# A change to a kernel

A Trainium2 kernel in raw Bass. Each change is traced through the code before it is run; then its result is given, and at the end why.

## The inputs

From the reference program:

~~~python
D_MODEL = 1024
BATCH = 1
SEQ = 256
DEPTH = 1
NSA_HEADS = 8
NSA_KV_GROUPS = 2
NSA_HPG = NSA_HEADS // NSA_KV_GROUPS
NSA_HEAD_DIM = 64
CMP_BLOCK = 32
CMP_STRIDE = 16
CMP_HIDDEN = 256
SLC_BLOCK = 64
SLC_COUNT = 16
WINDOW = 512
Q_BLOCK = 128
ROPE_THETA = 500000.0
ROPE_DIM = NSA_HEAD_DIM // 4
RET_HEADS = 4
RET_HEAD_DIM = 128
RET_CHUNK = 128
RET_ROT_BASE = 10000.0
MLP_HIDDEN = 4 * D_MODEL
NORM_EPS = 1e-6
NEG = -1e30
BIG = 1e30
NSA_Q_W = NSA_HEADS * NSA_HEAD_DIM
NSA_KV_W = NSA_KV_GROUPS * NSA_HEAD_DIM
RET_W = RET_HEADS * RET_HEAD_DIM
IN_SIZES = (NSA_Q_W, NSA_KV_W, NSA_KV_W, NSA_KV_W, NSA_KV_W, NSA_KV_W, NSA_KV_W, 3 * NSA_HEADS,
            RET_W, RET_W, RET_W, RET_W, D_MODEL, D_MODEL)
IN_WIDTH = sum(IN_SIZES)
MEM_LEN = 256
EPS = 1e-6
CHUNK = 64
SSD_D_INNER = D_MODEL
SSD_HEAD_DIM = 64
SSD_HEADS = SSD_D_INNER // SSD_HEAD_DIM
SSD_GROUPS = 2
SSD_STATE = 128
SSD_CONV = 4
SSD_CONV_CH = SSD_D_INNER + 2 * SSD_GROUPS * SSD_STATE
DT_MIN = 1e-3
def setup_inputs(seed=0):
    out = dict(first_inputs(seed))
    for name, value in second_inputs(seed + 1).items():
        if name != "x":
            out[name + "_2"] = value
    return out
def setup_inputs(seed=0):
    import zlib
    import numpy as np
    out = dict(_drawn_inputs(seed))
    spreads = {}
    factors = {'norm_mix': 2.808,
     'cmp_pos_k': 8.0,
     'cmp_pos_v': 2.811,
     'norm_mix_2': 2.838,
     'ssd_conv_b_2': 4.543,
     'ssd_norm_2': 5.445,
     'gla_b_a_2': 8.0,
     'gla_norm_2': 8.0,
     'norm_xattn_2': 8.0,
     'norm_mem_2': 8.0,
     'norm_ffn_2': 12.1,
     'norm_final_2': 8.011,
     'ssd_D_2': 8.0}
    for name, (base, spread) in spreads.items():
        noise = np.random.default_rng([zlib.crc32(name.encode()), seed]).standard_normal(out[name].shape)
        drawn = base * np.exp(spread * noise) if base else spread * noise
        out[name] = __import__('jax').numpy.asarray(drawn.astype(out[name].dtype))
    for name, factor in factors.items():
        out[name] = (out[name] * factor).astype(out[name].dtype)
    return out
~~~

## The kernel

This version passes the check below. Parts that the changes do not touch are left out, as marked.

~~~python
import math
from collections import deque, namedtuple
from contextlib import ExitStack
import numpy as np
import concourse.bass as bass
import concourse.mybir as mybir
F32 = mybir.dt.float32
F32R = mybir.dt.float32r
I32 = mybir.dt.int32
ALU = mybir.AluOpType
ACT = mybir.ActivationFunctionType
AX = mybir.AxisListType
P = 128
D = 1024
EPS = 1e-6
NEG = -1e30
RAW = 4
PARTS = 5
TILE = 1024
ROOM = 28100
NEVER = 1 << 30
CONSTS = dict(upper=128, after=128, causal=128, cmask=30, crow=2, inv=72, keep=256, strips=32, own=8, decay=1024)
COLS = dict(norm_mix=8, norm_mlp=8, norm_mix_2=8, ssd_norm_2=8, gla_norm_2=2, norm_xattn_2=8, norm_mem_2=8,
            norm_ffn_2=8, conv_w=48, conv_b=12, gla_b=4, pe_k=16, pe_v=16)
# ... lines 25 to 34 stand in the diff
    "y_sq", "y_sum", "y_rstd", "y_out", "yT_gain", "yT_hi", "yT", "la", "la_min", "la_ln", "bcum", "bexp", "qt", "kt",
    "klast", "khexp", "kh", "dec", "e2", "r", "o_sum", "o_rstd", "o_out", "oT2_hi", "oT2",
    "px_max", "px", "mk_hi", "mk_lo", "mv_hi", "qx_hi", "pxT_hi", "ox_hi", "last_row", "last_sum", "out_act", "out_rows",
)
Group = namedtuple("Group", "bank at use")
class Tile:
    def __init__(self, i, srcs, k, n, raw, h, l, load):
        self.i, self.srcs, self.k, self.n = i, srcs, k, n
        self.raw, self.h, self.l = raw, h, l
        self.slot, self.load = i % RAW, load
        self.release = None
def offsets(sizes):
    at, out = 0, {}
# ... lines 48 to 59 left out
        self.tensor, self.at = tensor, at
# ... lines 61 to 64 left out
def build(nc, a, out):
    with ExitStack() as ctx:
        def sbuf(name, shape, dt=F32):
            return ctx.enter_context(nc.sbuf_tensor(name, shape, dt))
        raws, parts = sbuf("raws", [P, RAW, TILE]), sbuf("parts", [P, PARTS, 2, TILE], F32R)
        consts, cols = sbuf("consts", [P, offsets(CONSTS)[1]]), sbuf("cols", [P, offsets(COLS)[1]])
        rows, posi = sbuf("rows", [P, offsets(ROWS)[1]]), sbuf("posi", [P, 2], I32)
        x, big = sbuf("x", [P, 2, D]), sbuf("big", [P, 2, D])
        w2k, w2v, wa2 = sbuf("w2k", [P, 2, 2, 64]), sbuf("w2v", [P, 2, 64]), sbuf("wa2", [80, 512])
        ident_, junk, half, ssq = sbuf("ident", [P, P]), sbuf("junk", [P, D]), sbuf("half", [P, 16]), sbuf("ssq", [P, 256])
        rows_rstd = sbuf("rows_rstd", [P, 256])
        final_col = sbuf("final_col", [P, 16])
        ident = ident_[:, :]
# ... lines 78 to 80 left out
        psum = ctx.enter_context(nc.psum_tensor("ps", [P, 8, 512], F32))
        s = {n: ctx.enter_context(nc.semaphore("s_" + n)) for n in SEMS}
        landed = [ctx.enter_context(nc.semaphore(f"s_landed{i}")) for i in range(RAW)]
        taken = [ctx.enter_context(nc.semaphore(f"s_taken{b}")) for b in range(8)]
# ... lines 85 to 88 left out
        const, col, row = table(consts, CONSTS), table(cols, COLS), table(rows, ROWS)
        early = offsets(CONSTS)[0]["decay"][0]
        upper, after = const("upper"), const("after")
# ... lines 92 to 102 left out
        xT = pair(0, 8)
# ... lines 104 to 108 left out
        rstd = [[v[:, t:t + 1] for t in range(2)] for v in rstd2]
        zsums = [[stat(1) for _ in range(2)] for _ in range(2)]
        zsq, zboth, zrstd = ([stat(1) for _ in range(2)] for _ in range(3))
        mlp_rstd, x_scale, x_minus = stat(2), stat(2), stat(2)
        gain2 = final_col[:, 8:16]
# ... lines 114 to 120 left out
        qkv = r1.take(2 * 1560).rearrange("p (t n) -> p t n", t=2)
# ... lines 122 to 130 left out
        sig1, w1k = chunks(sig1_all, 16), sig1_all.rearrange("p (j n) -> p j n", j=16)
# ... lines 132 to 152 left out
        w1v = f32(4096, 4096).rearrange("p (j n) -> p j n", j=16)
        rqT, rkT = (chunks(r1.take(1024), 4) for _ in range(2))
        RS = chunks(rqk_all[:, 0:1536], 4)
        decay = chunks(const("decay"), 4)
# ... lines 157 to 185 left out
        X = r2.take(2048).rearrange("p (t n) -> p t n", t=2)
# ... lines 187 to 206 left out
        mem = zs_all.rearrange("p (t n) -> p t n", t=2)
# ... lines 208 to 219 left out
        dst_of = {MIX: xT, MLP: xT, MIX2: xT, MEM: memT, XATTN: xT, FFN: xT}
        BLOCKS = [(t, q) for q in range(2) for t in range(2)]
        where = {}
# ... lines 223 to 225 left out
        def tensor(e):
            count, uses, fifo, seen = 0, [0] * 8, deque(range(8)), {}
            def need(sem, n):
                if seen.get(id(sem), 0) < n:
                    seen[id(sem)] = n
                    e.wait_ge(sem, n)
            def out_of(*names):
                for name in names:
                    need(taken[where[name].bank], where[name].use)
# ... lines 235 to 256 left out
            def weight(src, k, n, paired=False):
# ... lines 258 to 265 left out
                load = 16 * len(srcs) + (tiles[i - RAW].load if i >= RAW else 0)
# ... lines 267 to 273 left out
            def fm(name, w, c0, cn, hT, ready, first=0, paired=False):
                K = w.shape[0] // P
                for q0 in range(256 * first, cn, 256):
                    nb = min(256, cn - q0)
                    own = [weight(w[k0 * P:(k0 + 4) * P, c0 + q0:c0 + q0 + nb], 4, nb, paired) for k0 in range(0, K, 4)]
                    b = bank()
                    for c in range(0, nb, P):
                        ps = psum[:, b, 2 * c:2 * c + 256]
                        for k in range(K):
                            t = own[k // 4]
                            need(s["lo"], t.i + 1)
                            ready(k)
                            wh, wl = (v[:, k % 4, c:c + P] for v in (t.h, t.l))
                            e.matmul(ps, wh, hT[0][:, k, :], start=k == 0, stop=False)
                            e.matmul(ps, wh, hT[1][:, k, :], start=False, stop=False)
                            last = e.matmul(ps, wl, hT[0][:, k, :], start=False, stop=k == K - 1)
                            if c + P >= nb and k % 4 == 3 and k < K - 1:
                                t.release = done(last)
                        if c + P < nb:
                            yield
                    ends(last, (name, q0 // 256), b)
                    own[-1].release = count
                    yield
            def tm(name, w, c0, cn, hT, ready, ahead=False, first=0, depths=None):
                K = w.shape[0] // P
                depths = depths or [2] * (K // 2)
                for b0 in range(512 * first, cn, 512):
                    nb = min(512, cn - b0)
                    own = [bank(), bank()]
                    tile_at = lambda k0, deep: weight(w[k0 * P:(k0 + deep) * P, c0 + b0:c0 + b0 + nb], deep, nb)
                    asked = None
                    k0 = 0
                    for deep, next_deep in zip(depths, depths[1:] + [0]):
                        w_ = asked or tile_at(k0, deep)
                        asked = None
                        need(s["lo"], w_.i + 1)
                        for t in range(2):
                            ps, tok = psum[:, own[t], 0:nb], slice(t * P, t * P + P)
                            for k in range(k0, k0 + deep):
                                ready(k, t)
                                wh, wl = w_.h[:, k - k0, :], w_.l[:, k - k0, :]
                                e.matmul(ps, hT[0][:, k, tok], wh, start=k == 0, stop=False)
                                e.matmul(ps, hT[0][:, k, tok], wl, start=False, stop=False)
                                last = e.matmul(ps, hT[1][:, k, tok], wh, start=False, stop=k == K - 1)
                            if not next_deep:
                                ends(last, (name, b0 // 512, t), own[t])
                        w_.release = done(last) if next_deep else count
                        k0 += deep
                        if ahead and next_deep:
                            asked = tile_at(k0, next_deep)
                        yield
            fill = iter(())
# ... lines 326 to 348 left out
            def chain(*gens):
                for g in gens:
                    yield from g
            def run(*gens):
                for _ in chain(fill, *gens):
                    pass
            def turn(name, ins):
                b = bank()
                need(s["ident"], 16)
                for i, v in enumerate(ins):
                    last = e.transpose(psum[0:v.shape[1], b, i * P:(i + 1) * P], v, ident)
                ends(last, name, b)
            def turn_x(u, t, q):
                turn(("turn", u, t, q), [x[:, t, 512 * q + P * j:512 * q + P * j + P] for j in range(4)])
            def turn_mem(t, q):
                need(s["mem"], 16)
                turn(("turn", MEM, t, q), [mem[:, t, 512 * q + P * j:512 * q + P * j + P] for j in range(4)])
            def spread_rstd(n, u):
                b = bank()
                need(s["spread"], n)
                for t in range(2):
                    last = e.transpose(psum[:, b, t * P:t * P + P], rows_rstd[:, t * P:t * P + P], ident)
                ends(last, ("spread", u), b)
            def lead(first, hT, ready):
                own = [bank() for _ in first]
                for k0 in (0, 4):
                    for (name, q, w, c0), b in zip(first, own):
                        w_ = weight(w[k0 * P:(k0 + 4) * P, c0 + 256 * q:c0 + 256 * q + 256], 4, 256)
# ... lines 377 to 391 left out
            def after_residual(u, name, first):
                units = lead(first, xT, x_ready(u))
                for t in range(2):
                    out_of((name, 1, t))
                    turn_x(u, t, 1)
                    next(units)
                for _ in units:
                    pass
            def residual(u, name, gen):
                for n, _ in enumerate(gen):
                    if n == 5:
                        where["tail", u] = Group(None, count, None)
                    if n == 4:
                        for t in range(2):
# ... lines 406 to 412 stand in the diff
                zeros = junk[:, 0:P]
# ... lines 414 to 437 stand in the diff
            for t in range(2):
                turn(("qT", t), [two_heads(t, 2 * c) for c in range(4)])
            def hidden(i, w1, name):
                b = bank()
                need(s["win_end"], 2)
                need(s["windows"], i + 1)
                need(s[name], 64)
# ... lines 445 to 449 left out
            def hidden_T(i):
                b = bank()
                out_of(("hid", i))
                need(s["consts"], 16)
# ... lines 454 to 457 left out
            turn("kT", [two_heads(t, at) for at in (KS, KW) for t in range(2)])
            need(s["again"], 1)
            turn(("win", 0), [two_heads(t, KC + i) for i in range(2) for t in range(2)])
            step()
            turn(("win", 1), [two_heads(t, VC + i) for i in range(2) for t in range(2)])
            step()
            hidden(0, w1k, "w1k")
            step()
            hidden(1, w1v, "w1v")
# ... lines 467 to 472 left out
            need(s["w2k"], 32)
            ends(group(psum[:, b, 0:30], [(w2k[:, c, :, :].rearrange("p r d -> p (r d)"), hid[0][:, c, :])
# ... lines 475 to 478 left out
            need(s["w2v"], 16)
            ends(group(psum[0:120, b, 0:64], [(hid[1][:, c, :], w2v[:, c, :]) for c in range(2)]), "vc", b)
# ... lines 481 to 649 left out
            fill = chain(tm("z", w2, 0, 1024, xT, x_ready(MIX2)), fm("gq", w2, 2576, 512, xT, x_ready(MIX2)),
# ... lines 651 to 750 left out
            for t in range(2):
                b = bank()
                c0, c1 = 2 * t * 64, 2 * t * 64 + 64
# ... lines 754 to 793 left out
            fill = chain(fm("mk", wkv, 0, D, memT, x_ready(MEM)), tm("mv", wkv, D, D, memT, x_ready(MEM)))
# ... lines 795 to 846 left out
        def scalar(e):
# ... lines 848 to 854 left out
            def round_tile():
                nonlocal hi
                t = tiles[hi]
                e.wait_ge(landed[t.slot], t.load)
                if gives_back(hi):
                    e.wait_ge(s["pe"], gives_back(hi))
                e.activation(t.h, t.raw, ACT.Copy).then_inc(s["hi"], 1)
                hi += 1
# ... lines 863 to 880 left out
            def emptied(inst, name):
                inst.then_inc(taken[where[name].bank], 1)
            def out_of(name):
                e.wait_ge(taken[where[name].bank], where[name].use)
            def copy_out(dst, src, name, f=ACT.Copy, scale=None):
                full(name)
                emptied(e.activation(dst, src, f, scale=scaled(*scale) if scale else 1.0), name)
            nsum = 0
            def sum_of(v, t, q, u):
                nonlocal nsum
                if nsum >= 2:
                    e.wait_ge(s["sumsq"], nsum - 1)
                h = 512 * (nsum % 2)
                nsum += 1
                e.activation(junk[:, h:h + 512], v[:, t, 512 * q:512 * q + 512], ACT.Square, accum_out=sums[sq_of[u]][t][q],
                             scale=1 / 32).then_inc(s["sumsq"], 1)
            def rounds(u, q, eager=False, ts=(0, 1)):
                for t in ts:
                    name = ("turn", u, t, q)
                    if not eager or (t and u == XATTN):
                        full(name)
                    out_of(name)
                    e.activation(dst_of[u][0][:, 4 * q:4 * q + 4, t * P:t * P + P],
                                 chunks(big[:, t, 512 * q:512 * q + 512], 4), ACT.Copy).then_inc(s["xT_hi"], 1)
            def mixed(u, sig):
                for q in range(4):
                    full((("second", u), q))
                    e.wait_ge(s["mix"], 4 * u + q + 1)
                    e.activation(mixT[u][0][:, 2 * q:2 * q + 2, :], sig[:, 8 + 2 * q:10 + 2 * q, :], ACT.Copy).then_inc(s["mix_hi"], 1)
            def residual(name, u):
                for q in range(2):
# ... lines 912 to 916 left out
                    if u != "final":
                        rounds(u, q, q == 1)
                        if q:
                            until(where["turn", u, 1, 1].at + 1)
                        for t in range(2):
                            sum_of(x, t, q, u)
            def gates(sig, name):
                for q in range(8):
                    yield where[name, q].at + 2
# ... lines 926 to 957 stand in the diff
                    v = psum[:, where["qkv", blk, t].bank, :]
                    if blk == 0:
                        o = heads[:, t, 0:8, :].rearrange("p (h g) d -> p g h d", g=2)
                        v = v.rearrange("p (g h d) -> p g h d", g=2, d=64)
                    elif blk == 1:
                        o = qkv[:, t, 64 * KC:64 * KW].rearrange("p (n c) -> p n c", c=192)[:, :, 0:P]
                        v = v.rearrange("p (n c) -> p n c", c=P)
                    else:
                        o, v = qkv[:, t, 64 * KW:64 * NG + 24], v[:, 0:280]
                    copy_out(o, v, ("qkv", blk, t), scale=(MIX, t))
# ... lines 968 to 973 left out
            def tm_out(dst, name, blocks, u, f=ACT.Copy):
                for blk in range(blocks):
                    for t in range(2):
# ... lines 977 to 979 left out
                        e.activation(dst[:, t, 512 * blk:512 * blk + 512], psum[:, g.bank, :], f,
                                     scale=scaled(u, t)).then_inc(taken[g.bank], 1)
            def projections():
                yield from tm_out(rq, "rq", 1, MIX)
                yield from tm_out(rk, "rk", 1, MIX)
                yield from tm_out(rg, "rg", 1, MIX, ACT.Silu)
                yield from tm_out(rv, "rv", 1, MIX)
            put_behind(projections())
            for i in range(2):
                full(("win", i))
                A, T = (halves(v) for v in (win_a[i], psum[:, where["win", i].bank, :]))
                step(e.activation(A[0:64, :, :], T[0:64, :, 0::2], ACT.Copy))
                step(e.activation(A[64:P, 0, :], T[64:P, 1, 1::2], ACT.Copy))
                emptied(e.activation(A[64:P, 1, :], T[64:P, 0, 1::2], ACT.Copy), ("win", i))
# ... lines 994 to 997 left out
            e.dma_start(consts[:, early:], a["consts"][:, early:]).then_inc(s["decay"], 16)
            for t in range(2):
                out_of(("qkv", 2, t))
# ... lines 1001 to 1026 left out
            def scores(p):
# ... lines 1028 to 1034 left out
                for g in range(2):
                    S = halves(psum[:, where["S", p, g].bank, 0:2 * nk])
                    for br in range(2):
                        n = 2 * g + br
                        inst = e.activation(probs_of(p)[:, g, br, :], S[:, br, :], ACT.Exp, bias=nmax[:, p, n:n + 1],
                                            scale=0.125, accum_out=psums[:, p, n:n + 1])
# ... lines 1041 to 1056 left out
            for p in range(8):
# ... lines 1058 to 1068 left out
                if p in (5, 7):
                    t = (p - 5) // 2
                    full(("retT", t))
                    e.activation(retT[0][:, :, t * P:t * P + P], chunks(psum[:, where["retT", t].bank, :], 4),
                                 ACT.Copy).then_inc(s["retT_hi"], 1)
                if p % 4 == 3:
                    t = p // 4
                    full(("O", t))
                    e.activation(nsaT[0][:, :, t * P:t * P + P], chunks(psum[:, where["O", t].bank, :], 4),
                                 ACT.Copy).then_inc(s["oT_hi"], 1)
# ... lines 1079 to 1084 left out
            def up(q):
# ... lines 1086 to 1092 left out
                e.activation(ups[q % 4][0], r, ACT.Copy).then_inc(s["up_hi"], 1)
# ... lines 1094 to 1096 left out
            for q in range(2):
                for t in range(2):
                    e.wait_ge(s["z"], 2 * q + t + 1)
                    c = slice(512 * q, 512 * q + 512)
                    e.activation(z_squares[:, t, c], z[:, t, c], ACT.Square, accum_out=zsums[t][q], scale=1 / 32).then_inc(s["zsq"], 1)
# ... lines 1102 to 1105 left out
            def conv_in(q):
                full(("cv", q))
                out_of(("cv", q))
                for i in (2 * q, 2 * q + 1):
                    e.activation(cv[:, i, :], craw[:, i, 0:256], ACT.Identity, scale=cw[:, i, 0:1],
                                 bias=col("conv_b")[:, i:i + 1]).then_inc(s["conv_in"], 1)
# ... lines 1112 to 1121 left out
            for t in range(2):
                e.wait_ge(s["zrstd"], t + 1)
                e.activation(x[:, t, :], z[:, t, :], ACT.Copy, scale=rstd[sq_of[MIX2]][t]).then_inc(s["y"], 1)
            conv_in(2)
            e.wait_ge(s["rows"], 80)
# ... lines 1127 to 1148 left out
            e.activation(cs, psum[:, where["cs"].bank, 0:256], ACT.Copy).then_inc(s["cs_hi"], 1)
# ... lines 1150 to 1152 left out
            def seg(q):
# ... lines 1154 to 1169 left out
                for t in range(2):
                    out_of(("seg", q, 1))
                    e.activation(E(t, q), E(t, q), ACT.Exp, scale=-1.0).then_inc(s["decays"], 1)
# ... lines 1173 to 1180 left out
            def y_out(t, g):
                full(("yT", t, g))
                e.wait_ge(s["yT_gain"], 2 * g + t + 1)
                e.activation(yT[0][:, 4 * g:4 * g + 4, t * P:t * P + P], chunks(xs[:, t, 512 * g:512 * g + 512], 4),
                             ACT.Copy).then_inc(s["yT_hi"], 1)
# ... lines 1186 to 1203 left out
            e.activation(tmpg, bcum, ACT.Exp, scale=1 / 16).then_inc(s["bexp"], 1)
            e.activation(kt_, bcum, ACT.Exp, scale=-1 / 16).then_inc(s["bexp"], 1)
            until(where["la", 1].at + 5)
            e.wait_ge(s["klast"], 1)
            e.activation(kh, kh, ACT.Exp, scale=1 / 16).then_inc(s["khexp"], 1)
            e.activation(dec.unsqueeze(2), bcum.rearrange("p h (c n) -> p (h c) n", c=4)[:, :, 63:64], ACT.Exp,
                         scale=1 / 16).then_inc(s["dec"], 1)
# ... lines 1211 to 1216 left out
            e.dma_start(mem, a["mem_2"].rearrange("b (t p) d -> p (b t) d", p=P)).then_inc(s["mem"], 16)
            def o_T(j):
                full(("oT", j))
                e.wait_ge(taken[where["oT", j].bank], where["oT", j].use)
                t, c0 = j // 2, 4 * (j % 2)
                e.activation(oT[0][:, c0:c0 + 4, t * P:t * P + P], chunks(gr[:, t, 512 * (j % 2):512 * (j % 2) + 512], 4),
                             ACT.Copy).then_inc(s["oT2_hi"], 1)
# ... lines 1224 to 1239 left out
            def projections3():
                for q in range(4):
                    g = where["mk", q]
                    yield g.at + 1
                    e.wait_ge(taken[g.bank], g.use)
                    e.activation(mkT[0][:, 2 * q:2 * q + 2, :], mk[:, 2 * q:2 * q + 2, :], ACT.Copy).then_inc(s["mk_hi"], 1)
                for blk in range(2):
                    for t in range(2):
# ... lines 1248 to 1250 left out
                        e.activation(mv[0][:, t, 512 * blk:512 * blk + 512], psum[:, g.bank, :], ACT.Copy,
                                     scale=scaled(MEM, t)).then_inc(s["mv_hi"], 1)
            put_behind(projections3())
            for q in range(4):
                full(("qx", q))
                e.activation(qx[:, 2 * q:2 * q + 2, :], halves(psum[:, where["qx", q].bank, :]), ACT.Copy).then_inc(s["qx_hi"], 1)
# ... lines 1257 to 1267 left out
            def px_T(h):
                full(("pxT", h))
                e.activation(pxT[0][:, h, :, :], halves(psum[:, where["pxT", h].bank, :]), ACT.Copy).then_inc(s["pxT_hi"], 1)
            px_T(0)
            px_T(1)
            for h in range(4):
# ... lines 1274 to 1276 left out
                e.activation(oxT[0][:, 2 * h:2 * h + 2, :], halves(psum[:, where["ox", h].bank, :]),
                             ACT.Copy).then_inc(s["ox_hi"], 1)
            residual("xo", FFN)
            until(where["spread", FFN].at)
            for q in range(11):
# ... lines 1282 to 1288 left out
                e.activation(ups[q % 4][0], tmps[q % 4], ACT.Copy).then_inc(s["up_hi"], 1)
# ... lines 1290 to 1296 left out
            e.wait_ge(s["sumsq"], nsum - 1)
            e.activation(junk[:, 512:768], x[:, 1, 512:768], ACT.Square, accum_out=sums[sq_of["final"]][1][1],
                         scale=1 / 32).then_inc(s["sumsq"], 1)
            e.wait_ge(s["rstd"], 2 * nth_rstd["final"] + 1)
            e.wait_ge(s["last_row"], 2)
            e.activation(x[:, 0, 0:512], big[:, 0, 0:512], ACT.Copy, scale=rstd[sq_of["final"]][0]).then_inc(s["out_act"], 1)
# ... lines 1303 to 1307 left out
            e.activation(junk[:, 768:D], x[:, 1, 768:D], ACT.Square, accum_out=sum_D, scale=1 / 32).then_inc(s["sumsq"], 1)
            e.wait_ge(s["rstd"], 2 * nth_rstd["final"] + 2)
            e.activation(x[:, 1, 0:512], big[:, 1, 0:512], ACT.Copy, scale=rstd[sq_of["final"]][1]).then_inc(s["out_act"], 1)
# ... lines 1311 to 1314 left out
        def vector(e):
# ... lines 1316 to 1322 left out
            def rest_of_tile():
                nonlocal lo
                t = tiles[lo]
                e.wait_ge(s["hi"], lo + 1)
                e.tensor_tensor(t.l, t.raw, t.h.bitcast(F32), ALU.subtract).then_inc(s["lo"], 1)
                lo += 1
            def until(v):
                nonlocal behind_at
                while True:
# ... lines 1332 to 1334 left out
                    if behind_at <= tile_at:
                        behind_at = next(behind, NEVER)
                    else:
                        rest_of_tile()
            def put_behind(gen):
# ... lines 1340 to 1342 left out
                behind_at = next(behind, NEVER)
# ... lines 1344 to 1346 left out
            def emptied(inst, name):
                inst.then_inc(taken[where[name].bank], 1)
            def out_of(name):
                e.wait_ge(taken[where[name].bank], where[name].use)
            def bank_of(name):
                return psum[:, where[name].bank, :]
# ... lines 1353 to 1356 left out
            def stt(o, i, sc, i1, op0, op1):
                return e.scalar_tensor_tensor(out=o, in0=i, scalar=sc, in1=i1, op0=op0, op1=op1)
            def rest(src, dst, hi_sem, n, done_sem):
                e.wait_ge(s[hi_sem], n)
                tt(dst[1], src, dst[0].bitcast(F32), ALU.subtract).then_inc(s[done_sem], 1)
            def place(dst, c0, t):
                return [v[:, c0:c0 + 4, t * P:t * P + P] for v in dst]
            def block_of(t, q):
                return chunks(big[:, t, 512 * q:512 * q + 512], 4)
            def gains(u, q, eager=False):
                for t in range(2):
                    name = ("turn", u, t, q)
                    if not eager or (t and u == XATTN):
                        until(where[name].at)
                    e.wait_ge(s["pe"], where[name].at)
                    emptied(tt(block_of(t, q), chunks(bank_of(name), 4), bc(gain_of[u][:, 4 * q:4 * q + 4], 2, [P, 4, P]),
# ... lines 1373 to 1379 stand in the diff
                        c = slice(512 * q, 512 * q + 512)
                        until(where["tail", u].at if q and u != "final" else where[name, q, t].at)
                        e.wait_ge(s["pe"], where[name, q, t].at)
                        if factor is None:
                            inst = tt(x[:, t, c], bank_of((name, q, t)), x[:, t, c], ALU.add)
                        else:
                            e.wait_ge(s[factor_in], n + t + 1)
                            inst = stt(x[:, t, c], bank_of((name, q, t)), factor[:, t:t + 1], x[:, t, c], ALU.mult, ALU.add)
                        emptied(inst, (name, q, t))
                    if u != "final":
                        gains(u, q, q == 1)
                        rests(u, q)
                if u == MIX2:
                    e.wait_ge(s["rows"], 80)
# ... lines 1394 to 1397 left out
            def spread(u):
                name = ("spread", u)
                full(name)
                emptied(e.tensor_copy(rows_rstd[:, :], bank_of(name)[:, 0:256]), name)
# ... lines 1402 to 1404 left out
            def fm_out(dst, name, pairs):
                for q in range(pairs):
# ... lines 1407 to 1409 left out
                    tt(dst[:, 2 * q:2 * q + 2, :], halves(psum[:, g.bank, :]), rows_of(2), ALU.mult).then_inc(taken[g.bank], 1)
            def gated(u, sig):
                for q in range(4):
                    name = ("first", u), q
# ... lines 1414 to 1416 left out
                    g = sig[:, 2 * q:2 * q + 2, :]
                    emptied(tt(g, halves(bank_of(name)), g, ALU.mult), name)
            def mixed(u, sig):
                until(where[("first", u), 3].at + 1)
                for q in range(4):
                    g, f, name = sig[:, 8 + 2 * q:10 + 2 * q, :], sig[:, 2 * q:2 * q + 2, :], (("second", u), q)
                    full(name)
                    e.wait_ge(s["gates"], 8 * u + q + 5)
                    emptied(tt(g, halves(bank_of(name)), g, ALU.mult), name)
                    out_of(name)
# ... lines 1427 to 1442 stand in the diff
            MAGIC = 1.5 * 2.0 ** 23
            TOP = 3.1415925
            until(where["qkv", 0, 1].at)
            e.wait_ge(s["pos"], 16)
            step(e.tensor_copy(posf, posi[:, :]))
            settle()
            e.wait_ge(s["consts"], 16)
            for t in range(2):
                step(ts(ang[:, t, :], const("inv"), posf[:, t:t + 1], ALU.mult))
            for i, quarter in enumerate((0.0, 0.25)):
# ... lines 1453 to 1458 left out
                step(ts(turns, turns, MAGIC, ALU.subtract))
                settle()
                step(stt(red, turns, -C1, ang, ALU.mult, ALU.add))
                settle()
                step(stt(red, turns, -C2, red, ALU.mult, ALU.add))
                settle()
                step(stt(red, turns, -C3, red, ALU.mult, ALU.add))
# ... lines 1466 to 1470 left out
                until(where["qkv", 0, 1].at + 2)
            rotated = {"q_rot": 0, "r_rot": 0}
            def rotate(o1, o2, i1, i2, c, sn, shape, sem):
# ... lines 1474 to 1484 left out
                tt(o1, v[0], v[1], ALU.subtract).then_inc(s[sem], 1)
# ... lines 1486 to 1510 left out
            e.wait_ge(s["cols"], 16)
            for i, pe_col in enumerate(("pe_k", "pe_v")):
# ... lines 1513 to 1516 left out
                tt(win_b[i][:, 0:480].rearrange("p (j g c) -> p j g c", j=16, g=2), src,
                   col(pe_col).unsqueeze(2).unsqueeze(3).to_broadcast([P, 16, 2, 15]), ALU.add).then_inc(s["windows"], 1)
# ... lines 1519 to 1540 left out
            tt(pc2, pc2, bc(mxc, 2, [P, 16, 15]), ALU.subtract).then_inc(s["pc_sub"], 1)
# ... lines 1542 to 1583 left out
            for p in range(8):
# ... lines 1585 to 1594 left out
                if p in (2, 3):
                    for h in (2 * p - 4, 2 * p - 3):
                        full(("RS", h))
                        e.wait_ge(s["decay"], 16)
# ... lines 1599 to 1627 left out
            e.wait_ge(s["gain2"], 1)
# ... lines 1629 to 1661 left out
            stt(e_, dt_, -1.0, dt_, ALU.mult, ALU.min).then_inc(s["soft_e"], 1)
# ... lines 1663 to 1666 left out
            tt(sel, ident[:, 0:16], ident[:, 32:48], ALU.add).then_inc(s["sel"], 1)
# ... lines 1668 to 1683 left out
            stt(a3, dt3, -1.0, bc(Aexp, 1, [P, 2, 16]), ALU.mult, ALU.mult).then_inc(s["a"], 1)
# ... lines 1685 to 1722 left out
            def y_part(t, g):
# ... lines 1724 to 1728 left out
                if t:
                    x1 = X[:, 1, c]
# ... lines 1731 to 1746 left out
            def y_T(t, g):
# ... lines 1748 to 1754 left out
                tt(l_, v, h_.bitcast(F32), ALU.subtract).then_inc(s["yT"], 1)
                e.sem_inc(taken[where[name].bank], 1)
# ... lines 1757 to 1792 left out
            stt(tmpg, la, -1.0, la, ALU.mult, ALU.min).then_inc(s["la_min"], 1)
# ... lines 1794 to 1803 left out
            stt(gq, gq, P ** -0.5, tmpg, ALU.mult, ALU.mult).then_inc(s["qt"], 1)
# ... lines 1805 to 1808 left out
            tt(by_chunk(kh), by_chunk(bcum)[:, :, 63:64].to_broadcast([P, 16, 64]), by_chunk(bcum),
               ALU.subtract).then_inc(s["klast"], 1)
# ... lines 1811 to 1824 left out
            def o_T(j):
                t, c0, name = j // 2, 4 * (j % 2), ("oT", j)
                o = gr[:, t, 512 * (j % 2):512 * (j % 2) + 512]
                full(name)
                gain = col("gla_norm_2").unsqueeze(1).unsqueeze(3).to_broadcast([P, 2, 2, P])
# ... lines 1830 to 1852 left out
            def projections3():
                for q in range(4):
# ... lines 1855 to 1857 left out
                    tt(keys, halves(psum[:, g.bank, :]), rows_of(2), ALU.mult).then_inc(taken[g.bank], 1)
                    yield g.at + 2
                    rest(keys, [v[:, 2 * q:2 * q + 2, :] for v in mkT], "mk_hi", q + 1, "mk_lo")
                for blk in range(2):
                    for t in range(2):
# ... lines 1863 to 1865 left out
                        e.wait_ge(s["rstd"], 2 * nth_rstd[MEM] + t + 1)
                        stt(mv[1][:, t, c], psum[:, g.bank, :], rstd[sq_of[MEM]][t], mv[0][:, t, c].bitcast(F32),
                            ALU.mult, ALU.subtract).then_inc(taken[g.bank], 1)
# ... lines 1869 to 1875 left out
            for h in range(4):
# ... lines 1877 to 1880 left out
                e.wait_ge(s["x_scale"], 2)
# ... lines 1882 to 1912 left out
            name, gain = ("down", 1), row("norm_final_2")
            e.wait_ge(s["rstd"], 2 * nth_rstd[FFN] + 2)
# ... lines 1915 to 1920 left out
            for t in range(2):
                out_of((name, 0, t))
                tt(big[:, t, 0:512], x[:, t, 0:512], gain[:, 0:512], ALU.mult).then_inc(s["last_row"], 1)
# ... lines 1924 to 1926 left out
            e.wait_ge(s["rstd"], 2 * nth_rstd["final"] + 1)
            out_of((name, 1, 0))
            stt(x[:, 0, 512:D], x[:, 0, 512:D], rstd[sq_of["final"]][0], gain[:, 512:D], ALU.mult, ALU.mult).then_inc(s["out_rows"], 1)
            out_of((name, 1, 1))
            tt(big[:, 1, 512:768], part, gain[:, 512:768], ALU.mult).then_inc(s["last_row"], 1)
            full("last")
            emptied(stt(rest_, bank_of("last")[:, 0:256], rstd[sq_of[FFN]][1], rest_, ALU.mult, ALU.add), "last")
            e.wait_ge(s["rstd"], 2 * nth_rstd["final"] + 2)
            e.wait_ge(s["last_row"], 3)
            ts(part, big[:, 1, 512:768], rstd[sq_of["final"]][1], ALU.mult).then_inc(s["out_rows"], 1)
            out_of("last")
            stt(rest_, rest_, rstd[sq_of["final"]][1], gain[:, 768:D], ALU.mult, ALU.mult).then_inc(s["out_rows"], 1)
            assert lo == len(tiles)
        block.vector(vector)
        def gpsimd(e):
# ... lines 1942 to 1951 left out
            def normed(after_, order):
                for t in range(2):
                    s0, s1 = sums[sq_of[after_]][t]
                    e.wait_ge(s["sumsq"], 4 * sq_of[after_] + order[t])
                    step(e.tensor_scalar(rstd[sq_of[after_]][t], s0, s1, EPS, ALU.add, ALU.add))
                    rsqrt(rstd[sq_of[after_]][t], "rstd")
            def spread(u, r, after):
                if after:
                    e.wait_ge(taken[where[after].bank], where[after].use)
                for t in range(2):
                    e.tensor_copy(rows_rstd[:, t * P:t * P + P], r[t].to_broadcast([P, P])).then_inc(s["spread"], 1)
# ... lines 1963 to 1966 left out
            normed(MIX, (2, 4))
            e.wait_ge(s["rstd"], 2)
            spread(MIX, rstd[sq_of[MIX]], None)
# ... lines 1970 to 1972 left out
            e.dma_start(final_col[:, 0:8], a["norm_final"].rearrange("(c p) -> p c", p=P),
                        allow_slow_non_contiguous=True).then_inc(s["final_col"], 16)
            for h in range(2):
                e.dma_start(w2k[:, :, h, :], a["cmp_k_w2"][0].rearrange("(c p) n -> p c n", p=P)).then_inc(s["w2k"], 16)
            e.dma_start(w2v[:, :, :], a["cmp_v_w2"][0].rearrange("(c p) n -> p c n", p=P)).then_inc(s["w2v"], 16)
            for i in range(2):
                c = slice(256 * i, 256 * i + 256)
                e.dma_start(wa2[64 * i:64 * i + 16, c], a["gla_w_a2_2"][0][:, c]).then_inc(s["wa2"], 16)
            e.wait_ge(s["final_col"], 16)
            e.wait_ge(s["cols"], 16)
            e.tensor_tensor(gain2, final_col[:, 0:8], col("norm_mix_2"), ALU.mult).then_inc(s["gain2"], 1)
            for t in range(2):
                e.wait_ge(s["ret_sq"], 4 * t + 4)
                rsqrt_mean(rrs[:, 4 * t:4 * t + 4], rss[:, 4 * t:4 * t + 4], P, "ret_rstd")
            for name in ROWS:
                v = a[name] if name.startswith("norm_final") else a[name][0]
                e.dma_start(row(name), v.partition_broadcast(P)).then_inc(s["rows"], 16)
            normed(MLP, (3, 4))
            for t in range(2):
# ... lines 1992 to 1998 stand in the diff
            e.memset(craw[:, :, 0:3], 0.0).then_inc(s["pad"], 1)
            for t in range(2):
                s0, s1 = sums[sq_of[MIX2]][t]
                r, sq, both, rr = rstd[sq_of[MIX2]][t], zsq[t], zboth[t], zrstd[t]
                e.wait_ge(s["sumsq"], 4 * sq_of[MIX2] + 3 + t)
                step(e.tensor_scalar(r, s0, s1, EPS, ALU.add, ALU.add))
                settle()
# ... lines 2006 to 2008 left out
                e.wait_ge(s["zsq"], 3 + t)
# ... lines 2010 to 2015 left out
                e.tensor_tensor(rr, rr, r, ALU.mult).then_inc(s["zrstd"], 1)
            e.wait_ge(s["zrstd"], 2)
            spread(MIX2, zrstd, ("sig", 7))
# ... lines 2019 to 2036 left out
            e.wait_ge(s["rstd"], 2 * nth_rstd[MEM] + 2)
            spread(MEM, rstd[sq_of[MEM]], ("sig2", 7))
            normed(XATTN, (3, 4))
            e.wait_ge(s["rstd"], 2 * nth_rstd[XATTN] + 2)
            for v, f in ((x_scale, 1 / 16), (x_minus, -1 / 16)):
                e.tensor_scalar(v, rstd2[sq_of[XATTN]], f, None, ALU.mult).then_inc(s["x_scale"], 1)
            normed(FFN, (3, 4))
            e.wait_ge(s["rstd"], 2 * nth_rstd[FFN] + 2)
            spread(FFN, rstd[sq_of[FFN]], ("mk", 3))
            of, n = sums[sq_of["final"]], 4 * sq_of["final"]
            before_0, before_1, before_D = last_sums
            e.wait_ge(s["sumsq"], n + 2)
# ... lines 2049 to 2051 left out
            e.wait_ge(s["sumsq"], n + 3)
            r = rstd[sq_of["final"]][0]
            step(e.tensor_tensor(r, of[0][1], before_0, ALU.add))
            settle()
            e.tensor_tensor(r, r, half[:, 0:1], ALU.pow).then_inc(s["rstd"], 1)
            e.wait_ge(s["sumsq"], n + 4)
            step(e.tensor_tensor(before_D, of[1][1], before_1, ALU.add))
            settle()
            e.wait_ge(s["sumsq"], n + 5)
            r = rstd[sq_of["final"]][1]
            step(e.tensor_tensor(r, sum_D, before_D, ALU.add))
            settle()
            e.tensor_tensor(r, r, half[:, 0:1], ALU.pow).then_inc(s["rstd"], 1)
# ... lines 2065 to 2072 stand in the diff
                    before = tiles[t.i - RAW]
# ... lines 2074 to 2080 stand in the diff
                if n is not None:
                    name, to, w1 = ("w1k", w1k, a["cmp_k_w1"][0]) if n < 4 else ("w1v", w1v, a["cmp_v_w1"][0])
                    j = 4 * (n % 4)
                    e.dma_start(to[:, j:j + 4, :], w1[j * P:(j + 4) * P, :].rearrange("(k p) n -> p k n", p=P)).then_inc(s[name], 16)
            o = out.rearrange("b (t p) d -> p (b t) d", p=P)
            for t, n in ((0, 1), (1, 3)):
                e.wait_ge(s["out_rows"], n)
                e.dma_start(o[:, t, 512:D], x[:, t, 512:D]).then_inc(s["out"], 16)
            e.wait_ge(s["out"], 64)
        block.sync(sync)
def shape_constants():
# ... lines 2092 to 2102 left out
    v["decay"] = np.concatenate([np.where(rel >= 0, np.exp(g * np.maximum(rel, 0)), 0.0) * P ** -0.5 for g in lg], 1)
# ... lines 2104 to 2118 left out
WEIGHTS = ["x", "w_in", "cmp_k_w1", "cmp_k_w2", "cmp_v_w1", "cmp_v_w2", "w_proj_a", "w_proj_b", "w_out", "w_up",
# ... lines 2120 to 2122 left out
def kernel(**inputs):
# ... lines 2124 to 2128 left out
    cols = {n: by_column(get[n]) for n in ("norm_mix", "norm_mlp", "norm_mix_2", "ssd_norm_2", "gla_norm_2",
# ... lines 2130 to 2147 left out
~~~

## The check

Each version is built for the chip and then run in the instruction-level simulator with its race detector on. The run must end, and the outputs must be finite and agree with the reference within bounds. A version can fail by a data race, a semaphore race, a deadlock, NaN or inf, wrong values, a read of memory that it has not written, or a refusal by the build. The simulator fills memory that was never written with NaN and refuses most reads of bytes that still belong to an earlier tile.

## Change 1, to the kernel above

~~~diff
--- before.py
+++ after.py
@@ -25,10 +25,10 @@
 ROWS = dict(norm_final=1024, norm_final_2=1024, ssd_dt_bias_2=16, ssd_A_log_2=16, ssd_D_2=16)
 MIX, MLP, MIX2, MEM, XATTN, FFN = range(6)
 SEMS = (
-    "x00", "x01", "x10", "x11", "gain", "ident", "consts", "decay", "cols", "rows", "pos", "w1k", "w1v", "w2k", "w2v", "wa2", "mem", "out",
+    "x_first", "x_second", "x01", "x11", "ident", "consts", "decay", "cols", "rows", "pos", "w1k", "w1v", "w2k", "w2v", "wa2", "mem", "out",
     "pe", "hi", "lo",
     "act_step", "dve_step", "pool_step",
-    "final_col", "gain2", "sumsq", "zsq", "rstd", "z", "zrstd", "mlp_rstd", "x_scale", "spread", "xT_hi", "xT", "y",
+    "final_col", "gain2", "sumsq", "zsq", "rstd", "z", "zrstd", "mlp_rstd", "x_scale", "spread", "first_hi", "first", "xT_hi", "xT", "y",
     "zeros", "red", "trig", "q_rot", "r_rot", "gsig", "again", "no_keys", "win_end", "windows", "pc_sub", "pc_exp", "pc", "nmax", "weighed",
     "ret_sq", "ret_rstd", "ret", "oT_hi", "retT_hi", "gates", "mix", "mix_hi", "mixT", "up", "up_hi", "upT",
     "pad", "conv_in", "conv", "silu", "gated", "Aexp", "dt", "soft_e", "soft_exp", "soft_sq", "soft", "a", "a_twice", "narrow", "sel", "cs_hi", "decays", "X", "Xd", "E",
@@ -406,7 +406,9 @@
                             out_of((name, 0, t))
                             turn_x(u, t, 0)
             def x_ready(u):
-                return lambda k, t=1: need(s["xT"], 4 * u + (1 if k < 4 else 3) + t)
+                return lambda k, t=1: need(s["xT"], 4 * (u - 1) + (1 if k < 4 else 3) + t)
+            def first_ready(k, t=1):
+                need(s["first"], k + 1)
             def mixed_ready(u):
                 return lambda k, t=1: need(s["mixT"], 4 * u + k // 2 + 1)
             def idle(n):
@@ -414,24 +416,27 @@
                 for _ in range(n):
                     group(psum[:, fifo[0], 0:P], [(zeros, zeros)])
             need(s["zeros"], 1)
-            def x_half(q):
-                for t in range(2):
-                    need(s[f"x{t}{q}"], 16)
-                    turn_x(MIX, t, q)
+            def x_quarter(q, *loads):
+                for load in loads:
+                    need(s[load], 16)
+                turn(("turn", MIX, q), [x[:, t, 256 * q + P * c:256 * q + P * c + P] for c in range(2) for t in range(2)])
             idle(6)
-            x_half(0)
-            idle(5)
+            x_quarter(0, "x_first")
+            idle(3)
             w_in = a["w_in"][0]
-            units = tm("qkv", w_in, 0, 512, xT, x_ready(MIX), depths=[1, 1, 2, 2, 2])
+            units = tm("qkv", w_in, 0, 512, xT, first_ready, depths=[1, 1, 1, 1, 2, 2])
+            next(units)
+            x_quarter(1, "x_second")
             next(units)
             next(units)
-            x_half(1)
+            x_quarter(2, "x01", "x11")
+            x_quarter(3)
             run(units)
-            run(tm("qkv", w_in, 0, 1304, xT, x_ready(MIX), first=1))
+            run(tm("qkv", w_in, 0, 1304, xT, first_ready, first=1))
             spread_rstd(2, MIX)
-            fill = chain(*(tm(name, w_in, c0, 512, xT, x_ready(MIX), True)
+            fill = chain(*(tm(name, w_in, c0, 512, xT, first_ready, True)
                            for name, c0 in (("rq", 1304), ("rk", 1816), ("rg", 2840), ("rv", 2328))),
-                         fm("sig", w_in, 3352, 2048, xT, x_ready(MIX)))
+                         fm("sig", w_in, 3352, 2048, xT, first_ready))
             step(4)
             need(s["q_rot"], 2)
             two_heads = lambda t, at: qkv[:, t, 64 * at:64 * at + P]
@@ -926,32 +931,40 @@
                     out_of((name, q))
                     v = sig[:, 2 * q:2 * q + 2, :]
                     e.activation(v, v, ACT.Sigmoid).then_inc(s["gates"], 1)
-            xin = a["x"].rearrange("b (t p) d -> p (b t) d", p=P)
-            e.dma_start(x[:, 0, 0:512], xin[:, 0, 0:512]).then_inc(s["x00"], 16)
-            e.dma_start(cols[:, 0:8], a["cols"][:, 0:8]).then_inc(s["gain"], 16)
+            e.dma_start(ident, a["ident"]).then_inc(s["ident"], 16)
+            e.dma_start(cols[:, :], a["cols"]).then_inc(s["cols"], 16)
             def scaled(u, t):
                 if u == MIX2:
                     e.wait_ge(s["zrstd"], t + 1)
                     return zrstd[t]
                 e.wait_ge(s["rstd"], 2 * nth_rstd[u] + t + 1)
                 return rstd[sq_of[u]][t]
-            rounds(MIX, 0, True, (0,))
-            round_tile()
-            rounds(MIX, 0, True, (1,))
+            def first_rounds(q):
+                b = where["turn", MIX, q].bank
+                e.wait_ge(s["pe"], where["turn", MIX, q].at)
+                for k in (2 * q, 2 * q + 1):
+                    c = 256 * (k % 2)
+                    e.activation(xT[0][:, k, :], psum[:, b, c:c + 256], ACT.Copy,
+                                 scale=col("norm_mix")[:, k:k + 1]).then_inc(s["first_hi"], 1)
+            e.wait_ge(s["cols"], 16)
+            first_rounds(0)
             round_tile()
             round_tile()
-            e.dma_start(cols[:, 8:], a["cols"][:, 8:]).then_inc(s["cols"], 16)
+            first_rounds(1)
             round_tile()
-            rounds(MIX, 1, True)
             round_tile()
+            first_rounds(2)
+            first_rounds(3)
+            round_tile()
+            for load in ("x_first", "x_second", "x01"):
+                e.wait_ge(s[load], 16)
             for q in range(2):
-                e.wait_ge(s[f"x0{q}"], 16)
                 sum_of(x, 0, q, MIX)
             round_tile()
             e.dma_start(posi[:, :], a["pos"]).then_inc(s["pos"], 16)
             e.dma_start(consts[:, 0:early], a["consts"][:, 0:early]).then_inc(s["consts"], 16)
+            e.wait_ge(s["x11"], 16)
             for q in range(2):
-                e.wait_ge(s[f"x1{q}"], 16)
                 sum_of(x, 1, q, MIX)
             def qkv_out(blk):
                 for t in range(2):
@@ -1373,7 +1386,7 @@
                                ALU.mult), name)
             def rests(u, q, ts=(0, 1)):
                 for t in ts:
-                    rest(block_of(t, q), place(dst_of[u], 4 * q, t), "xT_hi", 4 * u + 2 * q + t + 1, "xT")
+                    rest(block_of(t, q), place(dst_of[u], 4 * q, t), "xT_hi", 4 * (u - 1) + 2 * q + t + 1, "xT")
             def residual(name, u, factor=None, factor_in=None, n=0):
                 for q in range(2):
                     for t in range(2):
@@ -1427,16 +1440,25 @@
                     tt(g, g, f, ALU.add).then_inc(s["mix"], 1)
                     rest(g, [v[:, 2 * q:2 * q + 2, :] for v in mixT[u]], "mix_hi", 4 * u + q + 1, "mixT")
             e.memset(junk[:, 0:P], 0.0).then_inc(s["zeros"], 1)
-            e.wait_ge(s["gain"], 16)
-            gains(MIX, 0, True)
-            rests(MIX, 0, (0,))
-            rest_of_tile()
-            rests(MIX, 0, (1,))
+            def first_rests(q):
+                b = where["turn", MIX, q].bank
+                for k in (2 * q, 2 * q + 1):
+                    c = 256 * (k % 2)
+                    e.wait_ge(s["first_hi"], k + 1)
+                    inst = stt(xT[1][:, k, :], psum[:, b, c:c + 256], col("norm_mix")[:, k:k + 1],
+                               xT[0][:, k, :].bitcast(F32), ALU.mult, ALU.subtract)
+                    inst.then_inc(s["first"], 1)
+                e.wait_ge(s["first"], 2 * q + 2)
+                e.sem_inc(taken[b], 1)
+            first_rests(0)
             rest_of_tile()
             rest_of_tile()
-            gains(MIX, 1, True)
+            first_rests(1)
             rest_of_tile()
-            rests(MIX, 1)
+            rest_of_tile()
+            first_rests(2)
+            first_rests(3)
+            rest_of_tile()
             C1 = 6.28125
             C2 = float(np.float32(np.round((2 * math.pi - C1) * 2.0 ** 18) / 2.0 ** 18))
             C3 = float(np.float32(2 * math.pi - C1 - C2))
@@ -1992,7 +2014,7 @@
                 r = rstd[sq_of[MLP]][t]
                 e.wait_ge(s["rstd"], 2 * nth_rstd[MLP] + t + 1)
                 e.tensor_tensor(mlp_rstd[:, t:t + 1], r, r, ALU.mult).then_inc(s["mlp_rstd"], 1)
-            e.wait_ge(s["xT"], 4 * MIX2 + 4)
+            e.wait_ge(s["xT"], 4 * MIX2)
             for i, c0 in enumerate((5648, 2560)):
                 e.dma_start(narrow[:, :, 16 * i:16 * i + 16],
                             a["w_in_2"][0][:, c0:c0 + 16].rearrange("(k p) n -> p k n", p=P)).then_inc(s["narrow"], 16)
@@ -2065,8 +2087,7 @@
         block.gpsimd(gpsimd)
         def sync(e):
             xin = a["x"].rearrange("b (t p) d -> p (b t) d", p=P)
-            e.dma_start(ident, a["ident"]).then_inc(s["ident"], 16)
-            e.dma_start(x[:, 1, 0:512], xin[:, 1, 0:512]).then_inc(s["x10"], 16)
+            e.dma_start(x[:, :, 0:256], xin[:, :, 0:256]).then_inc(s["x_first"], 16)
             w1_behind = {7: 0, 9: 1, 11: 2, 12: 3, 17: 4, 18: 5, 19: 6, 21: 7}
             for t in tiles:
                 if t.i >= RAW:
@@ -2074,7 +2095,9 @@
                     e.wait_ge(s["lo"], before.i + 1)
                 for to, v in t.srcs:
                     e.dma_start(to, v).then_inc(landed[t.slot], 16)
-                if t.i == 2:
+                if t.i == 1:
+                    e.dma_start(x[:, :, 256:512], xin[:, :, 256:512]).then_inc(s["x_second"], 16)
+                if t.i == 3:
                     for half_ in range(2):
                         e.dma_start(x[:, half_, 512:], xin[:, half_, 512:]).then_inc(s[f"x{half_}1"], 16)
                 n = w1_behind.get(t.i)
~~~

### Trace

**Step 1. Hunks in order.**
- SEMS: drops `x00`, `x10`, `gain`; adds `x_first`, `x_second`, `first_hi`, `first`.
- Tensor `x_ready`: the base becomes `4 * (u - 1)`; `first_ready` waits on `first`.
- Tensor start: `x_quarter` puts four transposes in one bank; qkv depths become `[1,1,1,1,2,2]`; the MIX projections use `first_ready`.
- Scalar: `ident` and the whole of `cols` load from here; `first_rounds` reads PSUM into `xT[0]`; the place of the tiles among the rounds changes.
- Vector `rests`: the `xT_hi` target is shifted by 4.
- Vector start: `first_rests` reads PSUM into `xT[1]`, then does `sem_inc` on `taken[b]`.
- Gpsimd: the `xT` wait becomes `4 * MIX2`.
- Sync: `x` arrives as quarters 0 and 1 for both `t`, then two halves.

**Step 2. Does the layout match?** `x_quarter(q)` lists `for c in range(2) for t in range(2)`, so transpose i = 2c + t lands at columns 128i. For q=0: c=0 gives columns 0..255 (tokens of t=0, then t=1) and c=1 gives 256..511. `first_rounds` takes `c = 256 * (k % 2)` for k = 2q, 2q+1. For q=3 the source starts at 768 and 896, which are k=6 and 7. Row k of `xT` gets features 128k to 128k+127, and the scale is `col("norm_mix")[:, k:k + 1]`. Indices agree.

**Step 3. Is the arithmetic the same?** Earlier, big = turn × gain, then hi and rest. Now hi = rounded PSUM × gain and lo = PSUM × gain − hi by `stt(..., ALU.mult, ALU.subtract)`. The row statistic still enters later through `scaled(MIX, t)` and `spread`. Only `in0` is PSUM; the scalar and `in1` are SBUF, so the one-PSUM-input rule holds. Output goes to SBUF.

**Step 4. Are x, cols and ident written before use?** Quarter 0 needs `x_first` (both t, 0:256), quarter 1 `x_second` (256:512), quarters 2 and 3 `x01` and `x11` (512:, each t). PE's waits cover every byte. ACT waits `x_first`, `x_second`, `x01` before the t=0 sums and `x11` before the t=1 sums. ACT waits `cols` 16 before `first_rounds(0)`. DVE reads `norm_mix` with no cols wait of its own, but after `first_hi >= k + 1`, an increment ACT makes after its cols wait. `turn` has `need(s["ident"], 16)`. Every load semaphore here gets one full 16 and is waited at 16.

**Step 5. First trips: can the four queues block?**
- Sync: x_first, tiles 0, 1, x_second, tiles 2, 3, x01, x11, then tile 4 after lo 1.
- ACT: k=0,1; tiles 0,1; k=2,3; tiles 2,3; k=4..7; tile 4; sums; tile 5.
- DVE: k=0,1; tiles 0,1; k=2,3; tiles 2,3; k=4..7; tile 4.
- PE: quarter 0; unit 0 (lo 1, first 1); quarter 1; unit 1 (lo 2, first 2); unit 2 (lo 3, first 3); quarters 2, 3; unit 3 (lo 4, first 4); units 4, 5.

Quarter 1 follows unit 0, whose needs are DVE's first three items. Quarter 2 follows unit 2: `first` 3 and tile 2 come before `first_rests(2)`, and ACT's tile 3 comes before `first_rounds(2)`. Tile 4 takes the fifth part. Tile 5 reuses part 0, released by unit 0. The last units need lo 5, then lo 6, which DVE reaches in `until(where["qkv", 0, 1].at)`. No cycle appears. Depths sum to 8 = K.

**Step 6. Bank reuse.** `bank` itself is left out, as is `fifo`'s return rule; with a bank going back to the queue when its group ends, quarter 0 has bank 0, qkv block 0 has 1 and 2, the quarters have 3, 4, 5, block 1 has 6, 7, and block 2 has 0, 3. Could block 2 wait for ever on bank 3? It needs quarter 1's bank released, and for bank 0 quarter 0's; DVE reaches these in `first_rests(1)` and `first_rests(0)`. Neither needs block 2. Four banks were taken by the old turns too.

**Step 7. Is `taken[b]` raised too early?** DVE does `e.wait_ge(s["first"], 2 * q + 2)` before `e.sem_inc(taken[b], 1)`. The increment is a sequencer action, but that wait is on completion of DVE's own reads, and each of those waited `first_hi`, raised on completion of ACT's read. Both readers are done. One increment per bank matches one use.

**Step 8. Do ACT and DVE read one bank together?** For q=0, ACT's k=0 raises `first_hi` to 1; DVE's k=0 stt on columns 0:256 may start while ACT runs k=1 on columns 256:512 of the same bank and partitions. Nothing orders these two reads. The Trainium skill's PSUM page counts two engines reading one bank and quadrant at once as a collision, with an error on the chip. No bytes are written by either, so there is no read/write or write/write race. Whether the check's detector also flags reads against reads is not shown by any printed line. This remains open as the one real risk.

**Step 9. The idle matmuls and `junk`.** `zeros` is `junk[:, 0:P]`; `sum_of` later overwrites junk. ACT has by then waited `pe` for quarter 1, which follows `idle(3)` in PE order, so the overwrite is after. `idle(3)` writes the front bank of the queue, still unused, and qkv's `start=k == 0` follows it.

**Step 10. Shifted counts.** `xT_hi` and `xT` now start at MLP: `4*(1-1)+2q+t+1` runs 1..4. `x_ready(MLP)` asks 1+t or 3+t. For FFN the base is 16, ending at 20. Gpsimd's 4·MIX2 = 8 equals the end of MIX2's rests, 4·1+4. The old value 12 was the same event. All printed `x_ready(MIX)` calls are replaced. `mixT` keeps 4·u, untouched, and `mixed` still raises it for MIX.

**Step 11. Removed writes and the tile shift.** `big` is no longer written for MIX; the printed readers of `big` follow `gains` of a later stage. An extra qkv tile moves the `w1_behind` loads one piece of work earlier; sync has no wait tied to those indices, and their readers wait `w1k` or `w1v` at 64. Sums still run t=0 q=0,1 then t=1, matching `normed(MIX, (2, 4))`.

**Step 12. Weighing.** Data flow, waits, bank release and renumbering close. The riskiest new access is DVE's PSUM read in `first_rests` beside ACT's: its data order is closed by `e.wait_ge(s["first_hi"], k + 1)`, and the bank's release by the wait on `first`. Read against read in that bank stays the main chance of failure, as a bank conflict. A pass is the likelier forecast.

Verdict before the run: it passes the check (chance of passing: 71 in 100).

### Result

The version failed with a data race.

~~~text
PsumBankConflict: PSUM bank conflict (core 0): DVE READ(ps) and the earlier Activation READ(ps) both use PSUM bank 0, partitions 0-31, and nothing orders them: the earlier instruction is Activation instruction #4 and engine DVE is only synchronized with Activation instructions through #3.
Prior Instruction I-7090 : ACT Activation out=[dt.float32r@room_r_set+256:[[28100, 128], [1, 256]]] in=[dt.float32@ps_set+256:[[4096, 128], [1, 256]], 0, dt.float32@cols_set+1:[[154, 128], [1, 1]], 0] func=ActivationFunctionType.Copy  update:S[s_first_hi]++1
Current Instruction I-8860 : DVE TensorScalarPtr wait:S[s_first_hi]>=1 out=[dt.float32r@room_r_set+2048:[[28100, 128], [1, 256]]] in=[dt.float32@ps_set:[[4096, 128], [1, 256]], dt.float32@cols_set:[[154, 128], [1, 1]], dt.float32@room_r_set:[[28100, 128], [1, 256]]] op0=AluOpType.mult reverse0=False op1=AluOpType.subtract reverse1=False apply_transpose=False is_tensor_scalar_addr=False is_scalar_tensor_tensor=True is_tensor_tensor_scan=False negate_second_output=False  update:S[s_first]++1
~~~

## Trying a fix

Step 8 found it: the message pairs DVE's k=0 read of `ps`, released by `s_first_hi>=1`, with Activation instruction #4, the k=1 read at +256, both in bank 0. DVE must wait for both ACT reads, count `2 * q + 2`; `first_rests` covers all four quarters.

~~~diff
--- before.py
+++ after.py
@@ -1445,5 +1445,5 @@
                 for k in (2 * q, 2 * q + 1):
                     c = 256 * (k % 2)
-                    e.wait_ge(s["first_hi"], k + 1)
+                    e.wait_ge(s["first_hi"], 2 * q + 2)
                     inst = stt(xT[1][:, k, :], psum[:, b, c:c + 256], col("norm_mix")[:, k:k + 1],
                                xT[0][:, k, :].bitcast(F32), ALU.mult, ALU.subtract)
~~~

ACT raises `first_hi` once per k, so `2 * q + 2` is reached only after its last read of quarter q's bank; its next reads use another bank. ACT issues both k without waiting for DVE between them, so no cycle is added, and `first` keeps its counts. The release through `taken[b]` is unchanged. The remaining risk is a second fault in the reordered start or in left-out lines that this early stop hid. Chance of passing: 85 in 100.

The patched version passed the check.

The pass confirms that ordering DVE's reads after both of ACT's cures the fault in all four quarters. "Its next reads use another bank" rests in part on the left-out `bank`. DVE's first chunk now waits for ACT's second. The second pass of the loop finds the wait already met, so one wait before the loop would do. The patched version was not run on a chip.

## Why change 1 failed

Two engines on one PSUM bank and quadrant must be ordered, reads against reads included, even at disjoint columns: the Trainium skill's PSUM page gives the rule. Before the change DVE alone read these turns, through `gains` into `big`, and ACT's `rounds` then read `big` in SBUF. On a chip, overlapping reads would raise `PSUM_COLLISION`, and colliding readers mostly get wrong data.

The trace in hindsight. Step 8 named the right pair and even cited the collision rule, but left it open as "the one real risk", because no printed line showed whether the detector flags reads against reads. The skill page counts a ScalarE read beside a VectorE read as a collision, without asking for a write, so the fault was already decided by the code. What proved false is the forecast of a pass in step 12.

Step 12 says of `e.wait_ge(s["first_hi"], k + 1)` that "data order is closed" by it. That holds for the bytes of one chunk, but the wait leaves ACT's other read of the bank unordered. Step 7 holds: by its `sem_inc` both chunks' reads are done, which protects the bank's reuse and not the reads inside it. Step 5 lists ACT's sums before tile 5, but the sums for t=1 come after that tile; the failure does not turn on this.

To carry over. When a change makes two of TensorE, ACT and DVE access one PSUM bank, check that every access by one engine is ordered against every access by the other in that bank and quadrant, reads and writes alike. A per-chunk semaphore can leave the neighbouring chunk's access unordered, and that is a fault even where neither engine writes the bank.
